# A change to a kernel

A Trainium2 kernel in Tile. Each change is traced through the code before it is run; then its result is given, and at the end why.

## The inputs

From the reference program:

~~~python
D_MODEL = 2048
BATCH = 1
SEQ = 256
DEPTH = 1
N_META = 16
N_HEADS = 8
N_KV_HEADS = 2
HEAD_DIM = 128
ATTN_WIDTH = N_HEADS * HEAD_DIM
KV_WIDTH = N_KV_HEADS * HEAD_DIM
N_IDX_HEADS = 16
IDX_DIM = 64
TOPK_MAX = 256
CONV_WIDTH = D_MODEL // 2
CONV_K = 3
D_FF = 5632
ROPE_THETA = 500000.0
ROT_DIV = 4
Q_BLOCK = 128
EPS = 1e-6
kernel_name = "hybrid_dsa_shortconv_macaron_block"
SPLITS = [ATTN_WIDTH, KV_WIDTH, KV_WIDTH, N_IDX_HEADS * IDX_DIM, IDX_DIM, N_IDX_HEADS,
          CONV_WIDTH, CONV_WIDTH, CONV_WIDTH, D_MODEL, D_MODEL]
IN_COLS = int(sum(SPLITS))
SPLIT_POINTS = [int(v) for v in np.cumsum(SPLITS)[:-1]]
_drawn_inputs = setup_inputs
def setup_inputs(seed: int = 0) -> dict:
    key = jax.random.key(seed)
    ks = jax.random.split(key, 20)
    f32 = jnp.float32
    def w(k, shape, fan_in):
        return jax.random.normal(k, shape, f32) * (fan_in ** -0.5)
    def gain(k, shape):
        return 1.0 + 0.02 * jax.random.normal(k, shape, f32)
    L = DEPTH
    return {
        "x": jax.random.normal(ks[0], (BATCH, SEQ, D_MODEL), f32),
        "meta_tokens": jax.random.normal(ks[1], (N_META, D_MODEL), f32),
        "ffn1_norm_g": gain(ks[2], (L, D_MODEL)),
        "ffn1_w_gate": w(ks[3], (L, D_MODEL, D_FF), D_MODEL),
        "ffn1_w_up": w(ks[4], (L, D_MODEL, D_FF), D_MODEL),
        "ffn1_w_down": w(ks[5], (L, D_FF, D_MODEL), D_FF),
        "mix_norm_g": gain(ks[6], (L, D_MODEL)),
        "w_in": w(ks[7], (L, D_MODEL, IN_COLS), D_MODEL),
        "q_norm_g": gain(ks[8], (L, HEAD_DIM)),
        "k_norm_g": gain(ks[9], (L, HEAD_DIM)),
        "conv_w": w(ks[10], (L, CONV_K, CONV_WIDTH), CONV_K),
        "conv_b": 0.01 * jax.random.normal(ks[11], (L, CONV_WIDTH), f32),
        "w_attn_branch": w(ks[12], (L, ATTN_WIDTH, D_MODEL), ATTN_WIDTH),
        "w_conv_branch": w(ks[13], (L, CONV_WIDTH, D_MODEL), CONV_WIDTH),
        "w_out": w(ks[14], (L, D_MODEL, D_MODEL), D_MODEL),
        "ffn2_norm_g": gain(ks[15], (L, D_MODEL)),
        "ffn2_w_gate": w(ks[16], (L, D_MODEL, D_FF), D_MODEL),
        "ffn2_w_up": w(ks[17], (L, D_MODEL, D_FF), D_MODEL),
        "ffn2_w_down": w(ks[18], (L, D_FF, D_MODEL), D_FF),
    }
def setup_inputs(seed=0):
    import zlib
    import numpy as np
    out = dict(_drawn_inputs(seed))
    spreads = {}
    factors = {'ffn1_norm_g': 4.243,
     'q_norm_g': 84.061,
     'k_norm_g': 27.85,
     'conv_b': 48.138,
     'ffn2_norm_g': 7.819}
    for name, (base, spread) in spreads.items():
        noise = np.random.default_rng([zlib.crc32(name.encode()), seed]).standard_normal(out[name].shape)
        drawn = base * np.exp(spread * noise) if base else spread * noise
        out[name] = __import__('jax').numpy.asarray(drawn.astype(out[name].dtype))
    for name, factor in factors.items():
        out[name] = (out[name] * factor).astype(out[name].dtype)
    return out
~~~

## The kernel

This version passes the check below. Parts that the changes do not touch are left out, as marked.

~~~python
from contextlib import ExitStack
import numpy as np
import concourse.bass as bass
import concourse.tile as tile
from concourse import mybir
from concourse._compat import with_exitstack
F32 = mybir.dt.float32
F32R = mybir.dt.float32r
AF = mybir.ActivationFunctionType
ALU = mybir.AluOpType
AX = mybir.AxisListType
P = 128
D = 2048
KD = D // P
# ... lines 15 to 17 left out
GROUPS = 6, 5
SEQ = 256
META = 16
T = META + SEQ
H = 8
# ... lines 23 to 26 left out
CW = 1024
KC = CW // P
# ... lines 29 to 39 left out
SIDE = [None, slice(0, META + P), slice(META + P, META + P + T)]
BOTH = META + P + T
NKW = DI + HI
SMALL = 3 * KD + 3 * KC + KC + 2 * HD
ROPE = 2 * 16 + 2 * 8
MM_BUFS = 4
RAW_BUFS = 3
SPLIT_BUFS = 4
AHEAD = 3
MORE = 0
MORE_RAW = 1
WARM = 4, 4, 1
LINE = 64
PITCH = 5 * LINE
LATER = LINE - META
SUB = 1024
HALF = 512
# ... lines 57 to 67 stand in the diff
RAW = 2048
LAG = dict(
# ... lines 70 to 76 stand in the diff
    out, i = [], 0
    while i < n:
        if i not in mixed:
            out += [(i, "0"), (i, "1")]
        else:
            out += [(i, x) for x in "ABCD"]
        i += 1
    return out
def down_mixed(g, d):
    return sorted((*DOWN_MIXED[GROUPS[g]], *(LAST_MORE if g and d else ())))
class Stream:
    def __init__(self, nc, raw_pool, split_pool):
        self.nc, self.raw_pool, self.split_pool = nc, raw_pool, split_pool
        self.loads, self.subs = [], []
        self.raw, self.ready = {}, {}
        self.n_loaded = self.n_split = self.at = 0
        self.blocks, self.waiting, self.steps = [], [], []
        self.first = []
        self.kept, self.done = 0, set()
        self.more, self.turn, self.ahead = [], 0, AHEAD
        self.more_raw, self.n_raw = [], 0
    def add(self, src, n, width, cuts=()):
        per = min(SUB // width, SUB // P)
        g = len(self.loads)
        self.loads.append((src, n * width, cuts))
        at = [0, *cuts, n] if cuts else [*range(0, n, per), n]
        for a, b in zip(at, at[1:]):
            view = lambda a=a, b=b: self.raw[g][:, a * width : b * width]
            self.subs.append((view, b - a, width, (g,) if b == n else ()))
    def add_part(self, name, src, made=None):
        def load(x):
            self.loads.append((x, x.shape[1], ()))
            return len(self.loads) - 1
        if name in "0A":
            self.own = load(src if name == "0" else src[:, HALF:]), name == "A" and load(made)
        g = self.own[name in "CD"]
        a, b = {"0": (0, 2), "1": (2, 4), "A": (0, 2), "B": (2, 3), "C": (0, 2), "D": (2, 4)}[name]
        self.subs.append((lambda: self.raw[g][:, a * HALF : b * HALF], b - a, HALF, (g,) if name in "1BD" else ()))
    def load_one(self, between=(), queues=()):
        src, n, cuts = self.loads[self.n_loaded]
        self.n_raw = (self.n_raw + 1) % (RAW_BUFS + len(self.more_raw))
        raw = self.more_raw[0] if self.more_raw and not self.n_raw else self.raw_pool.tile([P, RAW], F32, name="raw")
        at = [0, *(c * P for c in cuts), n]
        for a, b in zip(at, at[1:]):
            (queues.pop(0) if queues else self.nc.sync).dma_start(raw[:, a:b], src[:, a:b])
            if between:
                between.pop(0)()
        self.raw[self.n_loaded] = raw
# ... lines 125 to 132 left out
    def split(self, upto):
        nc = self.nc
        while self.n_split < min(upto, len(self.subs)):
# ... lines 136 to 139 left out
            hi, lo = self.place()
# ... lines 141 to 150 left out
    def place(self):
        if self.more:
            self.turn = (self.turn + 1) % (SPLIT_BUFS + len(self.more))
            if self.turn < len(self.more):
                return self.more[self.turn]
        return [self.split_pool.tile([P, SUB], F32R, name=n) for n in ("whi", "wlo")]
    def put(self, fn, slot):
        (self.waiting if slot % 2 else self.first).append((self.at + slot // 2, fn))
    def later(self, fn, lag=1, least=0):
        self.waiting.append((max(self.at + lag - 1, least), fn))
    def early(self, fn, lag=1, least=0):
        self.first.append((max(self.at + lag - 1, least), fn))
# ... lines 163 to 208 left out
):
    nc = tc.nc
    const = ctx.enter_context(tc.tile_pool(name="const", bufs=1))
    raw_pool = ctx.enter_context(tc.tile_pool(name="rawp", bufs=RAW_BUFS))
    split_pool = ctx.enter_context(tc.tile_pool(name="splitp", bufs=SPLIT_BUFS))
    tmp = ctx.enter_context(tc.tile_pool(name="tmp", bufs=2))
    psum = ctx.enter_context(tc.tile_pool(name="psum", bufs=MM_BUFS, space=bass.MemoryType.PSUM))
    ctx.enter_context(tc.manual_schedule())
    st = Stream(nc, raw_pool, split_pool)
    def chunks(src, i0, i1, width=P):
        for i in range(i0, i1):
            st.add(src[i], RAW // width, width)
    st.add(wgu1[0], RAW // P, P, (4, 8, 12))
    st.add(wgu1[1], RAW // P, P, (4, 8))
# ... lines 223 to 230 left out
    chunks(wcv, 0, 3 * KC)
# ... lines 232 to 235 left out
    made = []
    scratch = ctx.enter_context(tc.tile_pool(name="scratch", bufs=1, space=bass.MemoryType.DRAM))
    for g, n in enumerate(GROUPS):
        for f in range(n):
            now = sorted((*MIXED, *(FIFTH,) * ((g, f) in FIVE))) if gu else FIRST_MIXED
            sums = {i: scratch.tile([P, RAW], F32, name=f"made{gu + i}") for i in now}
            made += [(wgu2[gu + i], x) for i, x in sums.items()]
# ... lines 243 to 245 left out
        for d in (0, 2):
            now = down_mixed(g, d)
            sums = {i: scratch.tile([P, RAW], F32, name=f"sums{down + i}") for i in now}
            made += [(wd2[down + i], x) for i, x in sums.items()]
# ... lines 250 to 269 left out
    tmp.tile([P, 48], F32, name="fill", bufs=1)
# ... lines 271 to 288 left out
    st.later(tables, 16)
    o = 3 * KD
    gains = [first[:, :KD]] + [small[:, i * KD : (i + 1) * KD] for i in (1, 2)]
    cw = small[:, o : o + 3 * KC].rearrange("p (c k) -> p c k", k=3)
    cb = small[:, o + 3 * KC : o + 4 * KC]
    gq = small[:, o + 4 * KC : o + 4 * KC + HD]
    gk = small[:, o + 4 * KC + HD : o + 4 * KC + 2 * HD]
    def mm_tile(name="mm"):
        return psum.tile([P, 512], F32, name=name, tag="mm")
    def aux_tile(name="aux"):
        return psum.tile([P, 2, 512], F32, name=name, tag="aux", bufs=2)
# ... lines 300 to 313 left out
    def pair(ps, whi, wlo, x, first, last):
        nc.tensor.matmul(ps.rearrange("p (a t) -> p a t", a=2), whi, x, start=first, stop=False)
        nc.tensor.matmul(ps[:, :SEQ], wlo, x[:, 0, :], start=False, stop=last)
# ... lines 317 to 320 left out
    def tokens(ps_of, x, n):
        k = 0
        while k < n:
            blocks = [st.next()] + st.rest()
            for j, ps in ps_of.items():
                for i, (whi, wlo) in enumerate(blocks):
# ... lines 327 to 335 left out
    def quads(c, m, x, mixed, n, after_mixed, tail=False):
# ... lines 337 to 339 left out
        for i, name in order(n, mixed):
# ... lines 341 to 347 left out
            else:
# ... lines 349 to 352 left out
                unit = [(*p, b) for b, p in enumerate(unit[name])]
            plan.append((unit, i == max(mixed) and name == "D"))
        flat = [id(p[0]) for unit, _ in plan for p in unit]
        at = 0
# ... lines 357 to 368 left out
    def joined(out, ps):
        u = tmp.tile([P, T], F32, name="u", tag="sq")[:, :SEQ]
        nc.scalar.activation(u, ps[:, SEQ:], AF.Copy)
        nc.vector.tensor_add(out, ps[:, :SEQ], u)
    def add_to(x, ps, scale, pairs):
        n = x.shape[1]
        nc.vector.scalar_tensor_tensor(x, ps[:, :n], scale, x, op0=ALU.mult, op1=ALU.add)
        if pairs:
            u = tmp.tile([P, T], F32, name="u", tag="sq")[:, :SEQ]
            nc.scalar.activation(u, ps[:, SEQ:], AF.Copy, scale=scale)
            nc.vector.tensor_add(x, x, u)
    def split_into(hi, lo, src):
        nc.scalar.activation(hi, src, AF.Copy)
        nc.vector.tensor_sub(lo, src, hi.bitcast(F32))
    def parts(at):
        return (lambda k, c0=0, c1=T: act[:, k, 0, at + c0 : at + c1]), (
            lambda k, c0=0, c1=T: act[:, k, 1, at + c0 : at + c1]
        )
    def next_act(d, gain, c0, at, by_vector=False):
# ... lines 388 to 395 left out
    def square(d, c0):
        x = h[:, d, c0:]
        to = ssq[d % 2][:, c0:]
        sq = to if d < 2 else tmp.tile([P, T], F32, name="sq")[:, c0:]
        nc.scalar.activation(sq, x, AF.Square)
        if d > 1:
            nc.vector.tensor_add(to, to, sq)
    def rsqrt(dst, src, shape, scale, view=lambda x: x):
        n, m = shape
        v, y, z = (view(tmp.tile([P, T], F32, name=f"rs_{i}", bufs=1)[:n, :m]) for i in "vyz")
        def root():
            nc.vector.tensor_scalar(v, src, scale, EPS, op0=ALU.mult, op1=ALU.add)
# ... lines 408 to 415 left out
    def turned(dst, src, rows, cols):
        nc.vector.transpose(dst[rows * 32 : rows * 32 + 32], src[cols * 32 : cols * 32 + 32])
    def norm(row, lag, cols=False):
        box = {}
# ... lines 420 to 428 left out
            box[0][1]()
            if cols:
                nc.vector.tensor_mul(R2, R, R)
                turned(rcol[:, 0], R[:, :32], 0, 0)
                for q in range(4):
                    turned(
                        rcol[:, 1:3], R[:, META:].rearrange("p (j r b) -> p r j b", r=4, b=32)[:, q], q, q
                    )
        st.later(total, lag)
        st.early(across, lag + 1)
        st.later(lambda: box[0][0](), lag + 1)
        st.later(inverse, lag + 2)
    def start_tiles(two, n, xhi, xlo):
        four = [two[i // 2][:, i % 2, :] for i in range(4)]
        for k in range(KD):
            for ps in four:
# ... lines 445 to 454 stand in the diff
        def sums(n):
            b12, b11, b22, b21 = (box["x"][:, i * HALF : (i + 1) * HALF] for i in range(4))
            to, a, b, op = (
                (b22, b22, b12, "sub"), (b12, b12, b11, "sub"), (b11, b22, b11, "add"), (b21, b21, b11, "sub")
            )[n]
            getattr(nc.vector, f"tensor_{op}")(to, a, b)
        st.later(load, 1, at)
        for n in range(4):
            st.later(lambda n=n: sums(n), 1, at + every + n)
        st.later(lambda: nc.gpsimd.dma_start(to, box["x"]), 1, at + every + 4)
    def ffn_features():
        n = T
        xhi, xlo = parts(LATER)
        with tc.tile_pool(name="ffn1", bufs=2, reuse_waits="tile") as fp:
            mid = fp.tile([P, FHALF, 2, PITCH], F32R, name="mid", bufs=1)
            i_hi, i_lo = (mid[:, :, i, PITCH - n :] for i in range(2))
            def gate(pg, box):
                box["t"] = fp.tile([P, n], F32, name="t")
                nc.vector.tensor_mul(box["t"], pg[:, :n], R)
            def silu(box):
                box["s"] = fp.tile([P, n], F32, name="s")
                nc.scalar.activation(box["s"], box["t"], AF.Silu)
            def times(pu, box):
                box["v"] = fp.tile([P, n], F32, name="v")
# ... lines 479 to 485 stand in the diff
            for c in range(2):
                for f in range(FHALF):
                    box = {}
                    side = int(c == 0 and f < 2)
                    if side:
                        if f == 0:
                            four = start_tiles(two, n, xhi, xlo)
                        pg, pu = four[2 * f : 2 * f + 2]
                    else:
                        pg, pu = mm_tile("pg"), mm_tile("pu")
                        fmajor(pg[:, :n], xhi, xlo, KD)
                    st.later(lambda pg=pg, box=box: gate(pg, box), 1, least)
                    st.later(lambda box=box: silu(box), 2, least + 1)
                    if not side:
                        fmajor(pu[:, :n], xhi, xlo, KD)
                    st.later(lambda pu=pu, box=box: times(pu, box), 1 + side, least + 1)
                    st.later(lambda f=f, box=box: split_into(i_hi[:, f, :], i_lo[:, f, :], box["v"]), 2 + side, least + 1)
                for d in range(KD):
                    pd = mm_tile("pd")
                    fmajor(pd[:, :n], lambda k: i_hi[:, k, :], lambda k: i_lo[:, k, :], FHALF)
                    st.later(lambda d=d, pd=pd: add_to(h[:, d], pd, 0.5, False))
                    if c == 1:
                        st.later(lambda d=d: (next_act(d, gains[1], 0, LATER), square(d, 0)), 2)
# ... lines 509 to 520 left out
    def move_blocks(x):
        hold = scratch.tile([P, 4, 2, P], F32, name="hold", bufs=2)
# ... lines 523 to 528 left out
    def ffn_tokens():
        with ExitStack() as pools:
            fp = pools.enter_context(tc.tile_pool(name="ffn2", bufs=1, reuse_waits="tile"))
            mid = fp.tile([P, 4 * GROUPS[0], 2, SEQ], F32R, name="mid")
            u = fp.tile([P, 4, 512], F32, name="u")
            order_of = [*FIRST_MIXED, *(i for i in MIXED if i not in FIRST_MIXED)]
            comb = fp.tile([P, 3, 3, 2, P], F32R, name="comb")
            kept = {i: [comb[:, n, q] for q in range(3)] for n, i in enumerate(order_of[:3])}
# ... lines 537 to 545 left out
            st.more = [[fp.tile([P, SUB], F32R, name=f"{n}{i}") for n in ("whi", "wlo")] for i in range(MORE)]
            st.ahead = AHEAD + MORE
            st.more_raw = [fp.tile([P, RAW], F32, name="raws") for _ in range(MORE_RAW)]
            below = fp.tile([P, min(len(DOWN_MIXED[6]), 3), 3, 2, P], F32R, name="below")
# ... lines 550 to 558 left out
            def put(fns, slots):
                for fn, slot in zip(fns, slots, strict=True):
                    st.put(fn, slot)
# ... lines 562 to 580 left out
            def act_combos(i):
                if i in order_of[:3]:
                    rest = [comb[:, order_of.index(i)]]
                else:
                    kept[i] = [
                        tmp.tile([P, T], F32R, name=f"rs_{n}", bufs=1)[:, : 2 * P].rearrange("p (i t) -> p i t", i=2)
# ... lines 587 to 591 left out
            extra = fp.tile([P, T], F32R, name="extra")
            def homes(g, n):
                if g or n < 3:
                    return [halves[:, 3 * n : 3 * n + 3, :, 0] if g else below[:, n]]
                if not spare:
                    three = [tmp.tile([P, T], F32R, name=x, tag="sq") for x in ("sum2", "sum3")] + [extra]
                    spare.extend(x[:, None, : 2 * P].rearrange("p q (i t) -> p q i t", i=2) for x in three)
# ... lines 599 to 608 left out
            late["x"] = lambda: fp.tile([P, 4, 2, P], F32, name="mt")
# ... lines 610 to 616 left out
            put((add_up, root, lambda: (inverse(), nc.scalar.activation(rcol[:, 1, :2], rcol[:, 0, :2], AF.Copy, scale=0.5), written.add("rcol"))), LAG["factors"])
# ... lines 618 to 645 left out
            def turn_gated(box):
                s = gate_of()
                def one(j):
                    if j == 0:
                        box["x"] = fp.tile([P, 4, 2, P], F32, name="mt")
                    turn_block(box["x"], s, j)
                return [lambda j=j: one(j) for j in range(2)]
            def split_blocks(to, box):
                out = []
                for j in range(2):
                    x = lambda j=j: box["x"][:, :, j].rearrange("p r (f b) -> p f r b", f=4)
                    hi, lo = (to[:, :, i, j * P : (j + 1) * P].rearrange("p f (r b) -> p f r b", r=4) for i in range(2))
# ... lines 658 to 662 left out
            def split_last(to, m, f, g):
                split_into(to[:, :, 0], to[:, :, 1], m)
                written.update({("mid", g, f, 0), ("mid", g, f, 1)})
            turns = [0]
            def banks():
                sides = []
                for _ in range(2):
                    one, two = mm_tile("one"), mm_tile("two")
                    sides.append((aux_tile("three"), one, two))
# ... lines 672 to 679 left out
            def half_to(to, x, j):
                scale = known("rcol", rcol[:, 1, j - 1 : j])
                nc.vector.scalar_tensor_tensor(to, x, scale, to, op0=ALU.mult, op1=ALU.add)
            def halves_to(to, x):
                for j in (1, 2):
                    half_to(to[:, j - 1], x[:, j - 1], j)
# ... lines 686 to 694 left out
            def fifth(q, part):
                return known("fifth", below[:, 0, q - 1, part] if q else below[:, 1, 0, part])
            def put_last(i, slots, base):
                fns = act_combos(i)
                for fn, at in zip(fns, 5 * (slots[0],) + 8 * (slots[1],), strict=True):
                    (st.waiting if at % 2 else st.first).append((base + at // 2, fn))
            for g, n in enumerate(GROUPS):
                for f in range(n):
                    box = {}
                    x, c, m = banks()
                    if f == g == 0:
                        for i, *slots in zip(order_of, LAG["act_combos"], LAG["act_split"]):
                            if i in order_of[3:]:
                                st.put(lambda i=i, slots=slots, base=st.at: put_last(i, slots, base), LAG["factors"][-1] + 1)
                            else:
                                put(act_combos(i), 5 * (slots[0],) + 4 * (slots[1],))
                    now = {i: mixed[i] for i in (MIXED if f or g else FIRST_MIXED)}
                    if (g, f) in FIVE:
                        now[FIFTH] = fifth
# ... lines 714 to 720 stand in the diff
                    to = mid[:, 4 * f : 4 * f + 4]
                    if f < n - 1:
                        put(times(), LAG["times"])
                        put(turn_gated(box), LAG["turn"])
                        st.put(lambda box=box: move_blocks(box["x"]), LAG["move"])
                        his, los = split_blocks(to, box)
                        for j in range(2):
                            st.put(his[j], LAG["hi"][j])
                            st.put(lambda lo=los[j], f=f, g=g, j=j: (lo(), written.add(("mid", g, f, j))), LAG["lo"][j])
                    else:
                        put(times(), LAG["last_times"])
                        def turn(r, box=box):
                            if r == 0:
                                box["m"] = fp.tile([P, 4, SEQ], F32, name="mt")
                            turn_columns(box["m"], gate_of(), r)
                        put([lambda r=r: turn(r) for r in range(4)], LAG["last_turn"])
                        st.put(lambda to=to, box=box, f=f, g=g: split_last(to, box["m"], f, g), LAG["last_split"])
                def middle_tokens(k, j, part, g=g):
                    return known(("mid", g, k // 4, j - 1), mid[:, k, part, (j - 1) * P : j * P])
                for q, (i, *slots) in enumerate(zip(DOWN_MIXED[n], LAG["below"], LAG["below_split"])):
                    fns = down_combos(g, q, i)
                    first = fns[0]
                    fns[0] = lambda first=first, i=i, g=g: ([known(("mid", g, i // 2, j), 0) for j in range(2)], first())
                    put(fns, 5 * (slots[0],) + (len(fns) - 5) * (slots[1],))
                for d in (0, 2):
                    x, c, m = banks()
                    every = (*DOWN_MIXED[n], *LAST_MORE)
                    now = {i: down_sum(g, every.index(i), i) for i in down_mixed(g, d)}
                    if g and d:
                        for i, *slots in zip(LAST_MORE, LAG["late_below"], LAG["late_split"]):
                            put(down_combos(g, every.index(i), i), 5 * (slots[0],) + 4 * (slots[1],))
                    def after(m=m, d=d):
                        put(spread(m), LAG["spread"])
                        put([lambda q=q: halves_to(ht[d + q], ends if q else u[:, 1:3]) for q in range(2)], LAG["half"])
                    quads(c, m, middle_tokens, now, 2 * n, after, g and d)
                    put(gather_down(d, x, c, g == 1), LAG["drain"] if not g else 4 * (0,))
            st.flush()
    ks = [(k,) for k in range(6)] + [(k, k + 1) for k in range(6, KD, 2)]
    def features(u):
        for d in ks[u]:
            next_act(d, gains[0], 0, LATER, d == 0)
    for u in range(len(ks)):
        if u <= AHEAD:
            features(u)
            st.split(u + 1)
        else:
            st.early(lambda u=u: features(u), u - AHEAD + 1)
    for d in range(KD):
        st.later(lambda d=d: square(d, 0), 5 + d * 7 // KD)
    ffn_features()
    late = {}
    with ExitStack() as mix:
        a_hi, a_lo = parts(LATER)
        mp = mix.enter_context(tc.tile_pool(name="mix", bufs=1, reuse_waits="tile"))
        small_pool = mix.enter_context(ExitStack())
# ... lines 776 to 784 stand in the diff
        keys = mp.tile([P, 3 * (META + T) + BOTH], F32, name="keys", tag="keys")
        kall = keys[:, : 3 * (META + T)].rearrange("p (g t) -> p g t", g=3)
        acc = keys[:, 3 * (META + T) :]
        zk = [mp.tile([P, G * HD + (NKW if j else HD)], F32, name=f"zk{j}") for j in range(3)]
        steps = st.steps
        def squares(ss, z, nh):
            for i in range(nh):
                junk = mw.tile([P, HD], F32, name="junk", bufs=1)[: z.shape[0]]
                nc.scalar.activation(junk, z[:, i, :], AF.Square, accum_out=ss[:, i : i + 1])
        def scaled(z, rr, nh, gain):
            for i in range(nh):
                nc.scalar.activation(z[:, i, :], z[:, i, :], AF.Copy, scale=rr[:, i : i + 1])
            nc.vector.tensor_mul(z, z, gain[:, None, :].to_broadcast([z.shape[0], nh, HD]))
        def rotation(z, j, rows, nh, half, at):
            cs = rope[:rows, j, at : at + half][:, None, :].to_broadcast([rows, nh, half])
            sn = rope[:rows, j, at + half : at + 2 * half][:, None, :].to_broadcast([rows, nh, half])
            x1, x2 = z[:, :, :half], z[:, :, half : 2 * half]
            t = mw.tile([P, 4, P], F32, name="rot", tag="rot", bufs=1)
            w = [t[:rows, i, : nh * half].rearrange("p (h d) -> p h d", d=half) for i in range(4)]
            def products():
                nc.vector.tensor_mul(w[0], x1, cs)
                nc.vector.tensor_mul(w[1], x2, sn)
                nc.vector.tensor_mul(w[2], x2, cs)
# ... lines 808 to 823 left out
        def visit(*fns):
            return lambda: [fn() for fn in fns]
        def keep(i, ps, rows):
            if i % 3 == 0:
                zf[i // 3] = soft_tile("zf").rearrange("p a t -> p (a t)")[:, : 3 * T].rearrange("p (i t) -> p i t", i=3)
            to = zf[i // 3][:rows, i % 3, :]
            if i < 3:
                nc.scalar.activation(to, ps[:rows, :T], AF.Copy)
            else:
                nc.vector.tensor_mul(to, ps[:, :T], R)
        for i, rows in enumerate((HD, HD, NKW, HD, HD)):
            ps = mm_tile("pkv")
            fmajor(ps[:rows, :T], a_hi, a_lo, KD)
            st.later(lambda i=i, ps=ps, rows=rows: keep(i, ps, rows))
        def kv_turn(j):
            px = aux_tile("pkv")
            for i, rows in enumerate((HD, HD, NKW, HD, HD)):
# ... lines 841 to 845 left out
            st.later(
# ... lines 847 to 851 left out
        def few_turn():
            for q in range(4):
                n = 3 if q < DI // 32 else 2
                to = zk[0].rearrange("p (i c b) -> p c i b", c=4, b=32)[:, q, :n]
                turned(to, zf[0][:, :n, :32], 0, q)
                to = vt[2].rearrange("p (i c b) -> p c i b", c=4, b=32)[:, q]
                turned(to, zf[1][:, :G, T - 32 :], 0, q)
# ... lines 859 to 861 left out
        ki2 = mw.tile([P, 3, 2, DI], F32, name="ki2", tag="cx", bufs=1)
        rows_of = [32, P, P]
        hss = mp.tile([P, 16], F32, name="hss")
        hrr = mp.tile([P, 16], F32, name="hrr")
        def heads(j, n, nh):
            return (zz[j - 1] if nh == H else zk[j])[:n, : nh * HD].rearrange("p (h d) -> p h d", d=HD)
# ... lines 868 to 872 left out
        def h_norm(m):
            root, inverse = rsqrt(hrr[:, :m], hss[:, :m], (P, m), 1.0 / HD)
            root()
            st.later(inverse)
# ... lines 877 to 886 left out
        def k_turn(j):
# ... lines 888 to 897 left out
            st.later(after)
# ... lines 899 to 903 left out
        steps += [nothing, visit(lambda: kv_turn(1), lambda: kv_turn(2)), few_turn]
        steps += [k_squares, lambda: h_norm(3 * G), nothing]
        steps += [lambda j=j: k_prep(j) for j in (0, 1, 2)] + [k_few]
        steps += [visit(lambda: k_turn(1), lambda: k_turn(2))]
        for i in range(2):
            pi = {j: mm_tile(f"pi{j}") for j in (1, 2)}
            tokens(pi, act_tokens, KD)
            for j in (1, 2):
                st.later(lambda i=i, j=j, ps=pi[j]: take(zz[j - 1][:, i * 512 : (i + 1) * 512], ps, j))
        def turn(dst, j):
            px = aux_tile("pqt")
            for c in range(8):
                nc.tensor.transpose(
                    px[:, c // 4, c % 4 * P : (c % 4 + 1) * P], zz[j - 1][:, c * P : (c + 1) * P], ident
                )
            st.later(
                lambda: nc.scalar.activation(
                    dst[:, :, (j - 1) * P : j * P], px.rearrange("p a (c t) -> p (a c) t", t=P), AF.Copy
                )
            )
# ... lines 924 to 926 left out
        def qi_steps():
            steps.extend([qi_prep, nothing, visit(*[lambda j=j: turn(qiT, j) for j in (1, 2)]), nothing])
            for g in (0, 2, 4, 6):
                steps.extend([visit(*[lambda g=g, i=i: index(g + i, 1 + i) for i in range(2)]), nothing])
            steps.extend(lambda i=i: top(1, i) for i in range(8))
        st.later(qi_steps)
        def pair_of(px):
            return px[:, :, :BOTH]
        def index(p, lag):
# ... lines 936 to 945 left out
            def after():
                r = soft_tile("relu")
                nc.scalar.activation(r, pair_of(px), AF.Relu)
                for a in range(2):
                    hh = 2 * p + a
                    for j in (1, 2):
                        x = acc[:, SIDE[j]]
                        nc.vector.scalar_tensor_tensor(
                            x, r[:, a, SIDE[j]], zk[j][:, 2 * HD + DI + hh : 2 * HD + DI + hh + 1],
                            cbias[:, SIDE[j]] if hh == 0 else x, op0=ALU.mult, op1=ALU.add,
                        )
            st.later(after, lag)
# ... lines 958 to 960 left out
            nc.vector.max(out=m8, in_=a)
            nc.vector.match_replace(out=a, in_to_replace=m8, in_values=a, imm_value=GONE)
        def mask():
            a = soft_tile("mask")[:, 0]
            nc.vector.tensor_scalar(a, acc, GONE_CUT, NEG, op0=ALU.is_gt, op1=ALU.mult)
            c = SIDE[2].start
            for to, at, n in ((0, 0, c), (c, c + SEQ, META), (c + META, c, SEQ)):
                nc.vector.tensor_tensor(
                    acc[:, to : to + n], a[:, at : at + n], cbias[:, at : at + n], op=ALU.min
                )
        pw, pT = {}, {}
        def scores(p, lag):
            px = aux_tile("psc")
            for a in range(2):
                hh = 2 * p + a
                for j in (1, 2):
# ... lines 977 to 983 stand in the diff
                    )
            def after():
                s = pw[p] = soft_tile("soft")
                nc.vector.scalar_tensor_tensor(
                    s, pair_of(px), SCALE, acc[:, None, :].to_broadcast([P, 2, BOTH]), op0=ALU.mult, op1=ALU.add
                )
                mx = mw.tile([P, 2, 2], F32, name="mx")
                sm = mw.tile([P, 2, 2], F32, name="sm")
                for j in (1, 2):
                    nc.vector.tensor_reduce(mx[:, j - 1], s[:, :, SIDE[j]], axis=AX.X, op=ALU.max, negate=True)
                def power():
                    for a in range(2):
                        for j in (1, 2):
                            x = s[:, a, SIDE[j]]
                            nc.scalar.activation(
                                x, x, AF.Exp, bias=mx[:, j - 1, a : a + 1], accum_out=sm[:, j - 1, a : a + 1]
# ... lines 1000 to 1005 left out
                st.later(power)
                st.early(share, 3)
            st.later(after, lag)
        def p_turn(p):
# ... lines 1010 to 1012 left out
            for a in range(2):
                for i, at in enumerate((0, c, c + P)):
                    nc.tensor.transpose(px[:, a, i * P : (i + 1) * P], s[:, a, at : at + P], ident)
                nc.tensor.transpose(px[: 2 * META, a, 3 * P :], s[:, a, c - 2 * META : c], ident)
            def after():
                tx = mp.tile([P, 2, 2, SEQ], F32, name=f"pTx{p}", tag=f"zz{p % 2}")
                tm = mw.tile([P, 2, META], F32, name="pTm")
                nc.gpsimd.memset(tx[:, :, 1, TAIL:P], 0.0)
                nc.gpsimd.memset(tm, 0.0)
                nc.scalar.activation(tx[:, :, 0, :], px[:, :, :SEQ], AF.Copy)
                nc.scalar.activation(tx[:, :, 1, P:], px[:, :, SEQ : SEQ + P], AF.Copy)
                nc.scalar.activation(tx[:META, :, 1, TAIL:P], px[:META, :, 3 * P + TAIL :], AF.Copy)
                nc.scalar.activation(tm[: 2 * META], px[: 2 * META, :, 3 * P + TAIL :], AF.Copy)
                pT[p] = tx, tm
            st.later(after)
        def values(p0):
            px = aux_tile("ppv")
            for i in range(2):
                p = p0 + i
                tx, tm = pT.pop(p)
                g = 2 * p // (H // G)
                cols = slice(g * HD, (g + 1) * HD)
                ph = px[:, i].rearrange("p (a t) -> p a t", a=2)
                nc.tensor.matmul(ph, vt[0][:, cols], tx[:, :, 0, :], start=True, stop=False)
                nc.tensor.matmul(ph[:, :, TAIL:], vt[1][:, cols], tx[:, :, 1, TAIL:], start=False, stop=False)
# ... lines 1038 to 1043 stand in the diff
            for j in (1, 2):
                z = heads(j, P, H)
                prep += [
                    lambda z=z, j=j: scaled(z, hrr[:, H * (j - 1) : H * j], H, gq),
                    *rotation(z, j, P, H, HD // 8, 0),
                ]
            new = [lambda j=j: squares(hss[:, H * (j - 1) : H * j], heads(j, P, H), H) for j in (1, 2)]
            new += [lambda: h_norm(2 * H)] + [nothing] * max(left - 3, 1)
# ... lines 1052 to 1058 stand in the diff
                new += [
                    visit(lambda p=p: scores(p, 1), lambda p=p: scores(p + 1, 2)), nothing, nothing, nothing, nothing,
                    visit(lambda p=p: p_turn(p), lambda p=p: p_turn(p + 1)), nothing,
                    lambda p=p: values(p), nothing,
                ]
            steps[:] = new
        for i in range(2):
            pq = {j: mm_tile(f"pq{j}") for j in (1, 2)}
            tokens(pq, act_tokens, KD)
            for j in (1, 2):
                st.later(lambda i=i, j=j, ps=pq[j]: take(zz[j - 1][:, i * 512 : (i + 1) * 512], ps, j))
        st.later(q_steps)
        CV0 = META - 2
        NV = SEQ + 2
        wide = (lambda k: a_hi(k, CV0)), (lambda k: a_lo(k, CV0))
        def narrow(k):
            return act[:, k, :, LATER + META : LATER + T]
        def conv_x(px):
            t = mw.tile([P, 2, NV], F32, name="cx", bufs=1)
            nc.vector.tensor_mul(t[:, 0, :], px[:, :NV], R2[:, CV0:])
            return t
        def conv_c(pcg, t):
            nc.vector.tensor_mul(t[:, 1, :], pcg[:, :NV], t[:, 0, :])
        def conv_first(c, t):
            y = mw.tile([P, SEQ], F32, name="cy")
            nc.scalar.activation(
                y, t[:, 1, :SEQ], AF.Identity, scale=cw[:, c, 0:1], bias=cb[:, c : c + 1]
            )
            return y
        def conv_rest(c, t, y):
            for i in (1, 2):
                nc.vector.scalar_tensor_tensor(
                    y, t[:, 1, i : i + SEQ], cw[:, c, i : i + 1], y, op0=ALU.mult, op1=ALU.add
                )
            nc.gpsimd.tensor_mul(y, y, R[:, META:])
        def conv_b(c, pb, y):
# ... lines 1095 to 1102 stand in the diff
            fmajor(px[:, :NV], *wide, KD)
            st.later(lambda px=px, box=box: box.update(x=conv_x(px)))
            fmajor(pcg[:, :NV], *wide, KD)
            st.later(lambda pcg=pcg, box=box: conv_c(pcg, box["x"]))
            st.later(lambda c=c, box=box: box.update(y=conv_first(c, box["x"])), 2)
            st.later(lambda c=c, box=box: conv_rest(c, box["x"], box["y"]), 2)
            paired(pb, narrow, KD)
            st.later(lambda c=c, pb=pb, box=box: conv_b(c, pb, box["y"]))
        while steps:
            steps.pop(0)()
            st.flush()
        jobs = []
        def jobs_pool():
# ... lines 1116 to 1123 stand in the diff
            sg = mp.tile([P, 2, 512], F32, name="sg", tag="vts")
            for j in (1, 2):
                nc.scalar.activation(sg[:, j - 1], pgt[j], AF.Sigmoid, scale=rcol[:, j, :1])
            return sg
        def conv_merge(g, pbr, sg):
            for j in (1, 2):
                nc.vector.tensor_mul(m[g // 2][:, g % 2, j - 1], pbr[j], sg[:, j - 1])
        places = [("c0",), ("c1",), ("zz0", "zz1"), ("tA",)]
        def attn_merge(g, pbr, sg):
            for j in (1, 2):
                nc.vector.tensor_mul(sg[:, j - 1], pbr[j], sg[:, j - 1])
            nc.vector.tensor_add(sg, sg, m[g // 2][:, g % 2])
            mt = mp.tile([P, 4, SEQ], F32, name="mt", tag="keys")
            per = 2 if g == 3 else 1
            for r in range(4):
                st.later(lambda r=r: turn_columns(mt, sg, r), 2 + r // per)
            st.later(lambda: to_ms(g, mt), 2 + 4 // per)
        def to_ms(g, mt):
            tags = places[g]
            n = 4 // len(tags)
            for i, tag in enumerate(tags):
                t = mp.tile([P, n, 2, SEQ], F32R, name=f"ms{4 * g + n * i}", tag=tag)
                split_into(t[:, :, 0], t[:, :, 1], mt[:, n * i : n * (i + 1)])
                ms.update({4 * g + n * i + k: t[:, k] for k in range(n)})
        def conv_out(k, j, part):
            return cs[k // 4][:, k % 4, part, (j - 1) * P : j * P]
        def attn_out(k, j, part):
            return ys[:, k, part, (j - 1) * P : j * P]
        spare = mp.tile([P, 2, 512], F32, name="spare", tag="zz0")
        def turn_h(g, r, q):
            src = h[:, 4 * g : 4 * g + 4, META:].rearrange("p f (j r b) -> p r j f b", j=2, r=4)[:, r]
            dst = (ht[g] if g else spare).rearrange("p j (f q b) -> p q j f b", f=4, q=4)[:, q]
            turned(dst, src, r, q)
        for g in range(4):
            for r in range(4):
                for q in (0, 2):
                    steps.append(lambda g=g, r=r, q=q: (turn_h(g, r, q), turn_h(g, r, q + 1)))
        steps.append(lambda: nc.scalar.activation(ht[0], spare, AF.Copy))
        for branch, merge in ((conv_out, conv_merge), (attn_out, attn_merge)):
            for g in range(4):
# ... lines 1164 to 1166 left out
                st.later(lambda pgt=pgt, box=box: box.update(s=gate(pgt)))
                pbr = {j: mm_tile(f"pbr{j}") for j in (1, 2)}
                tokens(pbr, branch, KC)
                st.later(lambda g=g, pbr=pbr, box=box, merge=merge: merge(g, pbr, box["s"]))
# ... lines 1171 to 1176 left out
        late["junk"] = lambda: mp.tile([P, 512], F32, name="junk", tag="vts")
        late["x"] = lambda: mp.tile([P, 4, 2, P], F32, name="mx", tag="keys")
# ... lines 1179 to 1184 left out
        def to_act(g, x):
            late["done"](g)
            for f in range(4):
                d = 4 * g + f
                hi, lo = (
                    act[:, d, i, LATER + META :][:, :SEQ].rearrange("p (j r b) -> p j r b", j=2, r=4) for i in range(2)
# ... lines 1191 to 1197 left out
        for g in range(4):
# ... lines 1199 to 1201 left out
            st.put(lambda g=g, po=po, box=box: add_out(g, po, box), LAG["out"][0])
            st.put(lambda g=g, box=box: turn_out(g, box), LAG["out"][1])
            st.put(lambda box=box: move_blocks(box["x"]), LAG["out"][2])
            st.put(lambda g=g, box=box: to_act(g, box["x"]), LAG["out"][3])
# ... lines 1206 to 1213 left out
def _chunks(tiles):
    flat = np.ascontiguousarray(tiles.transpose(1, 0, 2)).reshape(P, -1, RAW)
# ... lines 1216 to 1223 left out
def _quads(a, b):
    k = a.shape[1] // 512
    a, b = (x.reshape(P, k // 2, 2, 512).transpose(1, 0, 2, 3) for x in (a, b))
    return np.stack([b[:, :, 0], a[:, :, 0], b[:, :, 1], a[:, :, 1]], 2).reshape(-1, P, RAW)
def _down_quads(w):
    cut = GROUPS[0] * 512
# ... lines 1230 to 1235 left out
def _rope():
# ... lines 1237 to 1244 left out
    for j, (t0, n) in enumerate(TT):
# ... lines 1246 to 1248 left out
def _cbias():
    t = META + np.arange(SEQ).reshape(2, P).T[:, :, None]
    b = np.where(np.arange(T)[None, None, :] <= t, np.float32(0), np.float32(NEG)).astype(np.float32)
    return np.concatenate([b[:, 0, : SEEN[1]], b[:, 1]], 1)
def _layout(x, meta_tokens, ffn1_norm_g, ffn1_w_gate, ffn1_w_up, ffn1_w_down, mix_norm_g, w_in, q_norm_g,
            k_norm_g, conv_w, conv_b, w_attn_branch, w_conv_branch, w_out, ffn2_norm_g, ffn2_w_gate,
            ffn2_w_up, ffn2_w_down):
    hh = np.concatenate([meta_tokens, x[0]], 0)
    hh = hh.T.reshape(KD, P, T).transpose(1, 0, 2).reshape(P, -1)
    a = {"h": np.concatenate([_columns(ffn1_norm_g[0]), hh], 1)}
    a["small"] = np.ascontiguousarray(
        np.concatenate(
            [
# ... lines 1262 to 1264 left out
                conv_w[0].reshape(3, KC, P).transpose(2, 1, 0).reshape(P, 3 * KC),
# ... lines 1266 to 1276 left out
    widths = [H * HD, G * HD, G * HD, HI * DI, DI, HI, CW, CW, CW, D, D]
    at = np.concatenate([[0], np.cumsum(widths)])
# ... lines 1279 to 1282 left out
    a["wcv"] = np.stack([_tiles(xc, P), _tiles(gc_, P), _tiles(gb, P)], 1).reshape(3 * KC, P, KD * P)
# ... lines 1284 to 1289 left out
def kernel(**inputs):
# ... lines 1291 to 1295 left out
    for name in _INS:
        x = np.ascontiguousarray(laid[name])
        arrays[f"in_{name}_dram"] = x
        args.append(nc.dram_tensor(f"in_{name}_dram", x.shape, mybir.dt.from_np(x.dtype), kind="ExternalInput").ap())
    args.append(nc.dram_tensor("out_0_dram", (SEQ // P, P, D), F32, kind="ExternalOutput").ap())
# ... lines 1301 to 1304 left out
    return got.reshape(1, SEQ, D)
~~~

## The check

Each version is built for the chip and then run in the instruction-level simulator with its race detector on. The run must end, and the outputs must be finite and agree with the reference within bounds. A version can fail by a data race, a semaphore race, a deadlock, NaN or inf, wrong values, a read of memory that it has not written, or a refusal by the build. The simulator fills memory that was never written with NaN and refuses most reads of bytes that still belong to an earlier tile. Tile gives a tile its slot at its first write; tiles of one tag take their slots in the order in which the code first writes them, while other ready work may be reordered; a deadlock over slots is found when the kernel is built. The race detector takes semaphore waits and drains, with what follows from them, as order. Queue order serves between TensorE's matmuls and transposes, except in the row-tile case below; on another engine it does not order a compute instruction's write after an earlier compute instruction's read, whatever the distance. It also counts as data races, when nothing orders them, two engines on one PSUM bank and 32-partition quadrant, reads included; two matmuls from different row tiles of one tiling mode into one bank and quadrant; and two Pool instructions in which different Q7 cores both read or both write the same 16 partitions, the cores being counted from each operand's start partition. A wait on an engine's compute instruction covers its earlier compute instructions. Most reads of SBUF or PSUM bytes last written under another tensor's name are refused, padding included.

## Change 1, to the kernel above

~~~diff
--- before.py
+++ after.py
@@ -57,11 +57,14 @@
 MIXED = 1, 3, 5, 6
 FIRST_MIXED = 5,
 FIFTH = 4
-FIVE = ()
+FIVE = (*((0, f) for f in range(1, GROUPS[0])), *((1, f) for f in range(GROUPS[1])))
 LAST_MORE = 3, 4
 JOBS_FROM = 24
 JOBS_EVERY = 5
 JOBS = 46
+MID_JOBS = 10
+MID_FROM = 3
+MID_EVERY = 5
 LATE_FROM = 4
 LATE_EVERY = 6
 DOWN_MIXED = {6: (6, 8, 9, 10), 5: (5, 6, 7)}
@@ -70,7 +73,7 @@
     spread=(0, 0, 1, 1), gather=(0, 0, 0), silu=(1, 1), times=(1,), turn=(1, 1), move=4, hi=(28, 33),
     lo=(28, 33), last_times=(1,), last_turn=(5, 5, 8, 10), last_split=12, half=(3, 3), drain=(2, 4, 3),
     act_combos=(4, 12, 19, 32), factors=(7, 10, 12), out=(1, 1, 5, 17), act_split=(9, 14, 25, 33),
-    below=(12, 17, 22, 30, 34), below_split=(15, 20, 30, 34, 35), fifth=(22, 25), late_below=(0, 5),
+    below=(12, 17, 22, 30, 34), below_split=(15, 20, 30, 34, 35), fifth=(5, 5, 7, 7, 9, 11, 11, 13, 13), late_below=(0, 5),
     late_split=(0, 6),
 )
 def order(n, mixed):
@@ -445,10 +448,10 @@
                 whi, wlo = st.next()
                 mac(ps[:, :n], whi, wlo, xhi(k), xlo(k), k == 0, k == KD - 1)
         return four
-    def job(pool, bufs, src, to, at, every, touch):
+    def job(place, src, to, at, every, touch):
         box = {}
         def load():
-            box["x"] = pool[0].tile([P, RAW], F32, name="made", bufs=bufs)
+            box["x"] = place()
             if touch:
                 nc.vector.tensor_copy(box["x"][:, :1], ones[:, :1])
             nc.gpsimd.dma_start(box["x"], src)
@@ -479,7 +482,10 @@
                 nc.vector.tensor_mul(box["v"], pu[:, :n], R)
                 nc.vector.tensor_mul(box["v"], box["v"], box["s"])
             for i, (src, to) in enumerate(made[:JOBS]):
-                job([fp], 3, src, to, st.at + JOBS_FROM + i * JOBS_EVERY - 1, JOBS_EVERY, i < 3)
+                job(
+                    lambda: fp.tile([P, RAW], F32, name="made", bufs=3), src, to,
+                    st.at + JOBS_FROM + i * JOBS_EVERY - 1, JOBS_EVERY, i < 3,
+                )
             two = [aux_tile(f"start{i}") for i in range(2)]
             norm(two[0][:, :, T : T + T // 2], 13)
             least = st.at + 14
@@ -714,7 +720,7 @@
                     if (g, f) == (g, 1 - g) and any(at[0] == g for at in FIVE):
                         written.discard("fifth")
                         fns = combos(halves, FIFTH, [below[:, 1, :1], below[:, 0]], "fifth")
-                        put(fns, 5 * (LAG["fifth"][0],) + 4 * (LAG["fifth"][1],))
+                        put(fns, LAG["fifth"])
                     quads(c, m, lambda k, j, part: known(("act", k // 4), act_tokens(k, j, part)), now, 8, lambda m=m: put(spread(m), LAG["spread"]))
                     put(gather(x, c), LAG["gather"])
                     put(silu(), LAG["silu"])
@@ -776,9 +782,13 @@
         mw = small_pool.enter_context(tc.tile_pool(name="mixw", bufs=2, reuse_waits="tile"))
         zz = [mp.tile([P, 1024], F32, name=f"zz{j}", tag=f"zz{j}") for j in range(2)]
         qiT = mp.tile([P, 8, SEQ], F32, name="qiT", tag="tA")
-        qT = mp.tile([P, H, SEQ], F32, name="qT", tag="tB")
+        late_tiles = {}
         ys = mp.tile([P, H, 2, SEQ], F32R, name="ys")
-        cs = [mp.tile([P, KC // 2, 2, SEQ], F32R, name=f"cs{i}", tag=f"c{i}") for i in range(2)]
+        for i, (src, to) in enumerate(made[JOBS : JOBS + MID_JOBS]):
+            job(
+                lambda i=i: mp.tile([P, RAW], F32, name="made", tag=("c1", "tB")[i % 2]), src, to,
+                st.at + MID_FROM + i * MID_EVERY, MID_EVERY, i < 2,
+            )
         vts = mp.tile([P, 4, G * HD], F32, name="vts", tag="vts")
         vt = [vts[:, j] for j in range(3)]
         nc.gpsimd.memset(vt[2], 0.0)
@@ -977,7 +987,7 @@
                     at = META * (2 - j)
                     nc.tensor.matmul(
                         px[:, a, SIDE[j]],
-                        qT[:, hh, (j - 1) * P : j * P],
+                        late_tiles["qT"][:, hh, (j - 1) * P : j * P],
                         kall[:, hh // (H // G), at : at + SEEN[j]],
                         start=True,
                         stop=True,
@@ -1038,6 +1048,8 @@
                 nc.tensor.matmul(ph[:, :, P + TAIL :], vt[2][:, cols], tm, start=False, stop=True)
                 to = ys[:, 2 * p : 2 * p + 2]
                 st.later(lambda to=to, ph=ph: split_into(to[:, :, 0, :], to[:, :, 1, :], ph), 1 + i)
+        def place_q():
+            late_tiles["qT"] = mp.tile([P, H, SEQ], F32, name="qT", tag="tB")
         def q_steps():
             left = len(steps)
             prep = []
@@ -1052,7 +1064,9 @@
             tops = [lambda i=i: top(2, i) for i in range(8)]
             new += [prep[0], tops[0], prep[1], tops[1], visit(prep[2], tops[2])]
             new += [prep[3], tops[3], prep[4], tops[4], visit(prep[5], tops[5]), tops[6]]
-            new += [visit(*[lambda j=j: turn(qT, j) for j in (1, 2)]), tops[7], mask]
+            new += [visit(
+                place_q, *[lambda j=j: turn(late_tiles["qT"], j) for j in (1, 2)]
+            ), tops[7], mask]
             for i in range(left):
                 new[i] = visit(steps[i], new[i])
             for p in (0, 2):
@@ -1095,8 +1109,11 @@
             t = mw.tile([P, SEQ], F32, name="t", tag="cy")
             joined(t, pb)
             nc.vector.tensor_mul(y, t, y)
+            if c % 4 == 0:
+                cs.append(mp.tile([P, KC // 2, 2, SEQ], F32R, name=f"cs{c // 4}", tag=f"c{c // 4}"))
             to = cs[c // 4][:, c % 4]
             split_into(to[:, 0, :], to[:, 1, :], y)
+        cs = []
         for c in range(KC):
             box = {}
             px, pcg, pb = mm_tile("pxc"), mm_tile("pcg"), mm_tile("pb")
@@ -1116,8 +1133,11 @@
             small_pool.close()
             jobs.append(mix.enter_context(tc.tile_pool(name="jobs", bufs=2, reuse_waits="tile")))
         st.later(jobs_pool, 3)
-        for i, (src, to) in enumerate(made[JOBS:]):
-            job(jobs, 2, src, to, st.at + LATE_FROM + i * LATE_EVERY, LATE_EVERY, i < 2)
+        for i, (src, to) in enumerate(made[JOBS + MID_JOBS :]):
+            job(
+                lambda: jobs[0].tile([P, RAW], F32, name="made", bufs=2), src, to,
+                st.at + LATE_FROM + i * LATE_EVERY, LATE_EVERY, i < 2,
+            )
         m = [mp.tile([P, 2, 2, 512], F32, name=f"m{i}", tag=t) for i, t in enumerate(("tA", "tB"))]
         ms = {}
         def gate(pgt):
~~~

### Trace

1. The hunks in order.
 - `FIVE` goes from empty to every `(g, f)` but (0,0), and `MID_JOBS`, `MID_FROM`, `MID_EVERY` appear. Touched: `made`, DRAM scratch, `below`.
 - `LAG["fifth"]` becomes nine slots.
 - `job` takes a `place` callable in place of pool and bufs.
 - The ffn1 caller passes `fp.tile(... bufs=3)` through a lambda.
 - `put(fns, LAG["fifth"])` replaces the expanded pair.
 - `qT` (tag `tB`) and `cs` (tags `c0`, `c1`) lose their early creation. Ten jobs use tags `c1` and `tB` of `mp`.
 - `scores` reads `late_tiles["qT"]`; `place_q` creates that tile just before `turn`.
 - `conv_b` creates `cs[c // 4]` at c = 0 and c = 4.
 - Late jobs start at `made[JOBS + MID_JOBS :]`.

2. Do the job counts cover all of `made`? Before, (0,0) has 1 entry and ten blocks have 4, giving 41. Down adds 4, 4, 3 and 3+2, giving 16, total 57: 46 early, 11 late. Now ten blocks have 5, giving 51+16 = 67: 46 early, 10 middle, 11 late. The slices `[:46]`, `[46:56]`, `[56:]` are disjoint and complete, so every scratch sum has a writer.

3. Does `put` still match? It uses `strict=True`. The old call had 5+4 = 9 slots; the new tuple 5,5,7,7,9,11,11,13,13 also has nine.

4. Is `fifth` written before it is read? For g=0 the combos are put at f=1, for g=1 at f=0, both just before `quads`. Slots 5 to 13 are odd, so they go to `waiting` at st.at+2 to +6, sums before splits. In `order`, i=0 takes 2 parts, 1 takes 4, 2 takes 2, 3 takes 4, so i=4 begins at the thirteenth part. Each part is one sub, as `add_part` appends one per name. Tick 6 precedes tick 12, and `known` guards the read.
 - The earliest user in group 0 is (0,1); (0,0) is outside `FIVE`, as `FIRST_MIXED` requires.
 - `fifth` reads `below[:, 0, q-1, part]` and `below[:, 1, 0, part]`, the two homes passed to `combos`. The body of `combos` is left out.

5. Does `below` collide with the down sums? `homes(0, n)` for n < 3 gives `below[:, n]`. Those are put after the loop over f, at slots 12 and later, once the reads of (0,5) have been emitted. The rewrite for g=1 comes at (1,0), after both down `quads` of group 0. Group 1's down sums go to `halves` instead, after (1,4), while `fifth` at (1,4) reads `below`. `written.discard("fifth")` stops a stale read from passing at g=1. Overwrites after reads are ordered by Tile's own dependencies, since the pieces are one tile.

6. Are the new tile shapes equal per tag? `made` is 2048 × 4 = 8192 bytes per partition. `cs` is 4×2×256×4 = 8192, `qT` is 8×256×4 = 8192, `m` is 2×2×512×4 = 8192. Neither tag grows. `jobs` keeps its two buffers, and the scratch growth is in DRAM.

7. How do the middle jobs rotate? Let b be `st.at` at the start of the mix. Job i loads at b+3+5i, sums at +5 to +8, stores at +9, that is b+12+5i. Job i+2, on the same tag, loads at b+13+5i, after that store.
 - Job 0 (`c1`): load b+3, store b+12. Job 2: load b+13.
 - Job 4 (`c1`): load b+23, store b+32.
 - Job 8 (`c1`): load b+43, store b+52. Job 9 (`tB`): load b+48, store b+57.
 With one slot per tag, each first write comes after the earlier tile's last access in code order. The callbacks of job i also enter the list before those of job i+2.

8. Does `cs1` come after job 8? Counting subs of 1024 columns: five key and value chunks at 2 each give about 10, `pi` 2×8 = 16, `pq` 16, so conv begins near b+42. Each conv chunk takes 3×2 = 6 subs, so c=4 begins at b+66 and its `conv_b` fires near b+72. Job 8 stores at b+52. The first `c1` job precedes any `cs1` write. `cs0` at c=0 has tag `c0`, which no job uses.

9. Does `qT` come after job 9? This is the narrow place: a `qT` write on `tB` ahead of job 9's write would leave job 9 waiting for `qT` to be released. Taking one step per sub (the driver of `steps` is left out), `q_steps` fires near b+42. Entries before `place_q`: 3, at least 1 `nothing`, then 5 and 6, so 15. That puts `place_q` near b+57, level with job 9's store.
 - What needs order is the slot, taken at first write. Job 9's first write is its load near b+48, nine ticks earlier.
 - `place_q` only calls `tile()`. The first write of `qT` is the `activation` that `turn` puts through `st.later`, after the transposes, near b+58, behind the store.
 - Leftover steps increase `left`, which can lengthen the `nothing` run but not shorten it.
 The printed counts give the order made, then `qT`, with no cycle.

10. Later users of `tB` and `c1`: `m[1]` follows the final `while steps` loop and its `st.flush()`, so `qT` has had its reads in `scores`. The `ms` tile on `c1` follows `conv_out`. `cs = []` stands before the loop that runs `conv_b`, and `cs[c // 4]` exists when indexed, since c=0 and c=4 append first.

11. Are the job's operands legal? `touch` copies `ones[:, :1]` into SBUF on VectorE and then a GpSimd DMA fills the tile; sums are SBUF to SBUF in FP32, four quarters within 2048. The output goes to DRAM scratch. The Trainium skill's DMA page says that a dependent DMA must wait for the first one's completion semaphore; Tile generates that wait here through the scratch tiles. Late jobs still find `jobs[0]`, since `jobs_pool` has lag 3 and the first load comes at 4. The lambdas need no loop variable except `i=i`, which is bound.

12. Numerically, one more of eight blocks uses combined products, the same scheme as `MIXED`; `max(mixed)` stays 6, so the `after_mixed` point does not move. The extra rounding is of the same kind as the four blocks already there.

13. No fault was found. The riskiest new access is `qT` taking `tB` behind job 9; by the count its first write, near b+58, comes past the store. What remains is the unseen driver of `steps` and the body of `combos`. The forecast is a pass.

Verdict before the run: it passes the check (chance of passing: 80 in 100).

### Result

The version passed the check. It also gave the right result on a Trainium2 chip.

## Why change 1 passed

A near version deadlocked:

~~~text
DeadlockException: Deadlock detected!
Tile raw_10440 (needed by I-10441, InstDMACopy from kernel.py::124) is waiting for a slot of tag 'raw' (without tag= or offset=, a tile's tag is its name) of pool 'rawp' (bufs=3); all of that tag's slots are held by raw_10221, raw_10299, raw_10364.
Tile cs0_10122 (needed by I-10374, InstActivation from kernel.py::384) is waiting for a slot of tag 'c0' of pool 'mix' (bufs=1); all of that tag's slots are held by made_10172.
If the tiles on a line above must be live at the same time, raise bufs= for their tag or give some of them another tag.
  line 1317, in kernel: with tile.TileContext(nc) as tc:
~~~

From that version to this one (the hunks that bear on the fault; 4 others are left out):

~~~diff
--- before.py
+++ after.py
@@ -783,9 +783,9 @@
         zz = [mp.tile([P, 1024], F32, name=f"zz{j}", tag=f"zz{j}") for j in range(2)]
         qiT = mp.tile([P, 8, SEQ], F32, name="qiT", tag="tA")
-        qT = mp.tile([P, H, SEQ], F32, name="qT", tag="tB")
+        late_tiles = {}
         ys = mp.tile([P, H, 2, SEQ], F32R, name="ys")
         for i, (src, to) in enumerate(made[JOBS : JOBS + MID_JOBS]):
             job(
-                lambda i=i: mp.tile([P, RAW], F32, name="made", tag=f"c{i % 2}"), src, to,
+                lambda i=i: mp.tile([P, RAW], F32, name="made", tag=("c1", "tB")[i % 2]), src, to,
                 st.at + MID_FROM + i * MID_EVERY, MID_EVERY, i < 2,
             )
@@ -1049,4 +1049,6 @@
                 to = ys[:, 2 * p : 2 * p + 2]
                 st.later(lambda to=to, ph=ph: split_into(to[:, :, 0, :], to[:, :, 1, :], ph), 1 + i)
+        def place_q():
+            late_tiles["qT"] = mp.tile([P, H, SEQ], F32, name="qT", tag="tB")
         def q_steps():
             left = len(steps)
@@ -1063,5 +1065,7 @@
             new += [prep[0], tops[0], prep[1], tops[1], visit(prep[2], tops[2])]
             new += [prep[3], tops[3], prep[4], tops[4], visit(prep[5], tops[5]), tops[6]]
-            new += [visit(*[lambda j=j: turn(qT, j) for j in (1, 2)]), tops[7], mask]
+            new += [visit(
+                place_q, *[lambda j=j: turn(late_tiles["qT"], j) for j in (1, 2)]
+            ), tops[7], mask]
             for i in range(left):
                 new[i] = visit(steps[i], new[i])
~~~

The riskiest place is the ten middle jobs, which borrow one-slot tags of `mp` that later tiles need. The settled rule is that a tile takes its slot at its first write. The message adds that a later tile of the tag waits while an earlier one holds the slot, so the earlier tile's last access must not be queued behind that wait.

In the near version the jobs used `tag=f"c{i % 2}"`, so job 8 took `c0`. With b as `st.at` at the start of the mix, it loads near b+43 and stores near b+52. The conv loop starts near b+42 and its first `split_into` writes `cs0` near b+48, inside that window. The message names this pair: `cs0` (I-10374, an activation) waits for `c0`, held by `made_10172`. The other line shows `raw` full; likely the splits that would free it sit behind the blocked activation.

Here `tag=("c1", "tB")[i % 2]` leaves `c0` free of jobs. The last `c1` job stores near b+52, and `cs1` is first written in `conv_b` for c = 4, near b+72. On `tB`, job 9 stores near b+57. `place_q` is the sixteenth step or later, which puts `qT`'s first write, in `turn`, near b+58. The driver of `steps` is left out, so that narrow margin is an estimate; the build found no cycle.

The trace in hindsight. The forecast was right. Steps 7 to 9 decided it: job rotation, `cs1` after job 8, `qT` after job 9. One statement in step 9 is false: "What needs order is the slot, taken at first write." In the near version job 8's load (b+43) also preceded the first write of `cs0` (b+48), yet the build deadlocked because job 8's last sums, on VectorE, were queued behind that write and the store (b+52) needs them; what the store needs must not be queued behind the later tile's first write. Step 9 did go on to place `qT` behind the store. Recounted, 57 and 67 entries, nine slots, the thirteenth part and b+72 hold. Steps 4 and 9 rested on the left-out body of `combos` and driver of `steps`; the passing run settles both for this version.

To carry over. When temporary tiles borrow a one-slot tag from a tile used later, place the last access of the final borrower, not only its first write, against the later tile's first write in the emitted order.
